# A change to a kernel

A Trainium2 kernel in Tile. Each change is traced through the code before it is run; then its result is given, and at the end why.

## The inputs

From the reference program:

~~~python
D_MODEL = 1024
BATCH = 1
SEQ = 256
DEPTH = 1
POOL_WIDTH = D_MODEL // 2
POOL_WINDOWS = (2, 4, 8, 16)
POOL_GROUPS = len(POOL_WINDOWS)
POOL_GROUP_DIM = POOL_WIDTH // POOL_GROUPS
HEAD_DIM = 64
ATTN_WIDTH = D_MODEL - POOL_WIDTH
ATTN_HEADS = ATTN_WIDTH // HEAD_DIM
MIX_WIDTH = POOL_WIDTH + ATTN_WIDTH
MOBA_BLOCK = 256
MOBA_TOPK = 3
Q_CHUNK = 128
ROPE_THETA = 10000.0
MEM_LEN = 256
XATTN_HEADS = 4
XATTN_HEAD_DIM = D_MODEL // XATTN_HEADS
D_FF = 2816
CONV_WIDTH = 3
EPS = 1e-6
kernel_name = 'hybrid_pool_moba_xattn_convffn'
_drawn_inputs = setup_inputs
def setup_inputs(seed: int = 0) -> dict:
    key = jax.random.key(seed)
    ks = jax.random.split(key, 24)
    f32 = jnp.float32
    def nrm(k, shape, scale):
        return jax.random.normal(k, shape, f32) * scale
    def gain(k, shape):
        return 1.0 + 0.1 * jax.random.normal(k, shape, f32)
    L = DEPTH
    return {
        'x': jax.random.normal(ks[0], (BATCH, SEQ, D_MODEL), f32),
        'mem': jax.random.normal(ks[1], (BATCH, MEM_LEN, D_MODEL), f32),
        'norm_mix_g': gain(ks[2], (L, D_MODEL)),
        'w_in': nrm(ks[3], (L, D_MODEL, POOL_WIDTH + 3 * ATTN_WIDTH), D_MODEL ** -0.5),
        'pool_w': nrm(ks[4], (L, POOL_GROUPS, POOL_GROUP_DIM, POOL_GROUP_DIM), POOL_GROUP_DIM ** -0.5),
        'pool_scale': gain(ks[5], (L, POOL_WIDTH)),
        'q_norm_g': gain(ks[6], (L, HEAD_DIM)),
        'k_norm_g': gain(ks[7], (L, HEAD_DIM)),
        'w_out': nrm(ks[8], (L, MIX_WIDTH, D_MODEL), MIX_WIDTH ** -0.5),
        'norm_xattn_g': gain(ks[9], (L, D_MODEL)),
        'norm_mem_g': gain(ks[10], (L, D_MODEL)),
        'w_xq': nrm(ks[11], (L, D_MODEL, D_MODEL), D_MODEL ** -0.5),
        'w_xkv': nrm(ks[12], (L, D_MODEL, 2 * D_MODEL), D_MODEL ** -0.5),
        'xq_norm_g': gain(ks[13], (L, XATTN_HEAD_DIM)),
        'xk_norm_g': gain(ks[14], (L, XATTN_HEAD_DIM)),
        'w_xo': nrm(ks[15], (L, D_MODEL, D_MODEL), D_MODEL ** -0.5),
        'norm_ffn_g': gain(ks[16], (L, D_MODEL)),
        'w_up': nrm(ks[17], (L, D_MODEL, 2 * D_FF), D_MODEL ** -0.5),
        'conv_w': nrm(ks[18], (L, CONV_WIDTH, 2 * D_FF), CONV_WIDTH ** -0.5),
        'conv_b': nrm(ks[19], (L, 2 * D_FF), 0.01),
        'w_down': nrm(ks[20], (L, D_FF, D_MODEL), D_FF ** -0.5),
    }
def setup_inputs(seed=0):
    import zlib
    import numpy as np
    out = dict(_drawn_inputs(seed))
    spreads = {}
    factors = {'q_norm_g': 4.457,
     'k_norm_g': 4.672,
     'norm_xattn_g': 5.819,
     'norm_mem_g': 4.079,
     'xq_norm_g': 5.522,
     'xk_norm_g': 5.912,
     'conv_b': 28.457,
     'norm_ffn_g': 2.77}
    for name, (base, spread) in spreads.items():
        noise = np.random.default_rng([zlib.crc32(name.encode()), seed]).standard_normal(out[name].shape)
        drawn = base * np.exp(spread * noise) if base else spread * noise
        out[name] = __import__('jax').numpy.asarray(drawn.astype(out[name].dtype))
    for name, factor in factors.items():
        out[name] = (out[name] * factor).astype(out[name].dtype)
    return out
~~~

## The kernel

This version passes the check below.

~~~python
from contextlib import ExitStack
import numpy as np
import concourse.bass as bass
import concourse.tile as tile
from concourse import mybir
from concourse._compat import with_exitstack
F32 = mybir.dt.float32
F32R = mybir.dt.float32r
I32 = mybir.dt.int32
AF = mybir.ActivationFunctionType
ALU = mybir.AluOpType
AX = mybir.AxisListType
P = 128
D = 1024
S = 256
KT = D // P
TT = S // P
DFF = 2816
NFF = DFF // P
HEADS = 8
HD = 64
XH = 4
XD = 256
WINDOWS = (2, 4, 8, 16)
EPS = 1e-6
UNIT = 1024
NEG = -float(2.0 ** 100)
LOOK = 4
LOOKS = [4, 4, 4, 4, 2, 3, 4, 2, 4, 4, 4, 1]
HOLD = [3, 1, 0]
RAW = 3
MISC = 8
FIRST = 4
WAIT_MEAN = [0]
WAIT_STAT = [2, 22, 8, 0, 0, 30, 14, 1]
WAIT_ROPE = [6, 6, 0, 0]
WAIT_QK = [12, 14, 11, 25, 0, 2]
WAIT_V = [2, 10]
WAIT_MEM = [2, 2, 5]
LATE_MEM = 6
MEM_TICKS = 2
WAIT_SCORE = [5, 4, 0, 9, 1, 6, 3, 1, 3, 5]
WAIT_ATTN = [0, 15, 1, 2, 2, 0, 0]
WAIT_POOL = [0, 8, 0, 7, 1, 5, 2, 2, 0]
WAIT_KEY = [0, 8, 7, 2, 0, 13, 5]
WAIT_R1 = [5]
WAIT_X = [3, 0, 0, 0, 10, 0, 6, 13, 8]
WAIT_VALUE = [32]
WAIT_R2 = [6, 7, 0, 0, 1]
WAIT_LOW = [2]
WAIT_UP = [6, 4, 5, 7, 9, 8]
WAIT_LAST = [0, 1, 2, 1, 2, 1]
WAIT_NEXT = WAIT_UP[:4] + [5, 4]
N_LAST = 3
SCALED = 3
ON_ACT = ("x", "m", "1")
WIDE_FIRST = {26: (0, 1), 34: (), 50: (0, 1), 58: (), 102: ()}
WARM = 8
C_GMIX, C_X = 0, KT
FIRST_X = [0] + [C_X + k * S for k in (1, 2, 4, 6, 8)]
FIRST_W = [0, 512, 1024, 1536, 2048]
C_GMEM, C_GX, C_GFFN = (C_X + KT * S + 8 * i for i in range(3))
C_GXQ = C_GFFN + KT
C_GXK, C_PS = C_GXQ + 2, C_GXQ + 4
C_CW = C_PS + 4
C_CB = C_CW + 3 * 2 * NFF
C_SCAL = C_CB + 2 * NFF
T_ID, T_MASK = 0, 128
T_COS, T_SIN = 384, 512
T_GQ, T_GQS, T_GK, T_GKS = 640, 704, 768, 832
T_CNT = 896
T_COLS = 960
@with_exitstack
def block_kernel(ctx: ExitStack, tc: tile.TileContext, wpack: bass.AP, xpack: bass.AP, scal: bass.AP,
                 memT: bass.AP, table: bass.AP, out: bass.AP):
    nc = tc.nc
    pe, act, dve, pool = nc.tensor, nc.scalar, nc.vector, nc.gpsimd
    const = ctx.enter_context(tc.tile_pool(name="const", bufs=1))
    wring = ctx.enter_context(tc.tile_pool(name="wring", bufs=1))
    pairs = ctx.enter_context(tc.tile_pool(name="pairs", bufs=4))
    temps = ctx.enter_context(tc.tile_pool(name="temps", bufs=1))
    small = ctx.enter_context(tc.tile_pool(name="small", bufs=1))
    psum = ctx.enter_context(tc.tile_pool(name="psum", bufs=1, space=bass.MemoryType.PSUM))
    ctx.enter_context(tc.manual_schedule())
    turn = [0]
    def bank():
        turn[0] += 1
        return psum.tile([P, 512], F32, name=f"bank{turn[0]}", tag="bank", bufs=8)
    def t2(name, dtype=F32):
        return temps.tile([P, 512], dtype, name=name, tag="t2", bufs=19)
    def t1(name):
        return temps.tile([P, S], F32, name=name, tag="t1", bufs=8)
    def pair(name, cols=KT * S):
        return pairs.tile([P, 2 * cols], F32R, name=name, tag="pair", bufs=4)
    def sm(name, n, dtype=F32):
        return small.tile([P, n], dtype, name=name)
    jobs = []
    def go(gen):
        job = [gen, True]
        jobs.append(job)
        step(job)
        return job
    def step(job):
        if next(job[0], jobs) is jobs:
            job[1] = False
    def tick():
        for job in list(jobs):
            if job[1]:
                step(job)
            if not job[1]:
                jobs.remove(job)
    def finish(*which):
        while any(job[1] for job in which):
            tick()
    def wait(n):
        for _ in range(n):
            yield
    def after(*which):
        while any(job[1] for job in which):
            yield
    sc = const.tile([P, C_SCAL], F32, name="sc")
    resid = sc[:, C_X:C_X + KT * S].rearrange("p (k s) -> p k s", k=KT)
    tab = const.tile([P, T_COLS], F32, name="tab")
    ident = tab[:, T_ID:T_ID + P]
    raw = {}
    split = {}
    n_units = wpack.shape[0] * 2
    next_load = [0]
    next_split = [0]
    look = [LOOKS[0]]
    def block(flat, lo, hi):
        return flat[P * lo:P * hi].rearrange("(p n) -> p n", p=P)
    def load_chunk(c, cuts=(0, 2 * UNIT), queue=nc.sync):
        raw[c] = wring.tile([P, 2 * UNIT], F32, name=f"raw{c}", tag="raw", bufs=RAW)
        for lo, hi in zip(cuts, cuts[1:]):
            load_part(c, lo, hi, queue)
        next_load[0] = c + 1
    def load_part(c, lo, hi, queue=nc.sync):
        src = wpack[c, :, lo:hi]
        if c == 0:
            src = block(wpack[c].rearrange("p n -> (p n)"), lo, hi)
        queue.dma_start(raw[c][:, lo:hi], src)
    def loads_to(c):
        while next_load[0] <= min(c, n_units // 2 - 1):
            load_chunk(next_load[0])
            if next_load[0] in side_loads:
                side_loads[next_load[0]]()
    low_done = set()
    misc = {}
    maskr = const.tile([P, 6 * P], F32R, name="maskr")
    maskr6 = maskr.rearrange("p (a s) -> p a s", a=6)
    def unit(u):
        c, i = divmod(u, 2)
        return raw[c][:, i * UNIT:(i + 1) * UNIT]
    def split_h(u, r=slice(0, UNIT), copy=act.copy):
        if u // 2 == MISC:
            for j in range(2 * (u % 2), 2 * (u % 2) + 2):
                misc[j] = maskr[:, 2 * P:] if j == 2 else t2(f"misc{j}", F32R)
                act.copy(misc[j], unit(u)[:, 512 * (j % 2):512 * (j % 2) + 512])
            return
        if u not in split:
            split[u] = [wring.tile([P, UNIT], F32R, name=f"wh{u}", tag="wh", bufs=LOOK + 3), None]
        copy(split[u][0][:, r], unit(u)[:, r])
    def split_l(u, r=slice(0, UNIT)):
        if u // 2 == MISC:
            if u % 2 == 1:
                misc["l"] = t2("misc_l", F32R)
                dve.tensor_tensor(misc["l"], unit(u)[:, 512:], misc[3].bitcast(F32), op=ALU.subtract)
            return
        if split[u][1] is None:
            split[u][1] = wring.tile([P, UNIT], F32R, name=f"wl{u}", tag="wl", bufs=LOOK + 2)
        h, l = split[u]
        dve.tensor_tensor(l[:, r], unit(u)[:, r], h[:, r].bitcast(F32), op=ALU.subtract)
    def need(u):
        while next_split[0] <= min(u + look[0] + 1, n_units):
            v = next_split[0]
            if v < n_units:
                loads_to(v // 2 + RAW - 1)
                split_h(v)
            if v > FIRST and v - 1 not in low_done:
                split_l(v - 1)
            next_split[0] += 1
        return split.get(u)
    cnt = [0]
    def rsqrt(x, n, quick=False):
        cnt[0] += 1
        y, t = sm(f"rs{cnt[0]}y", n), sm(f"rs{cnt[0]}t", n)
        dve.tensor_scalar(y.bitcast(I32), x.bitcast(I32), -0.5, float(0x5F3759DF), op0=ALU.mult, op1=ALU.add)
        for _ in range(3):
            if quick:
                dve.tensor_tensor(t, y, y, op=ALU.mult)
                dve.scalar_tensor_tensor(t, t, -0.5, x, op0=ALU.mult, op1=ALU.mult)
                dve.scalar_tensor_tensor(y, t, 1.5, y, op0=ALU.add, op1=ALU.mult)
                continue
            pool.tensor_tensor(t, y, y, op=ALU.mult)
            pool.tensor_tensor(t, t, x, op=ALU.mult)
            pool.tensor_scalar(t, t, -0.5, 1.5, op0=ALU.mult, op1=ALU.add)
            pool.tensor_tensor(y, t, y, op=ALU.mult)
        return y
    def head_scale(name, ss, n, width, small_eps):
        x = sm(name, TT * n)
        for tt in range(TT):
            c = slice(tt * n, (tt + 1) * n)
            dve.tensor_scalar(x[:, c], ss[:, c], 1.0 / width, col(small_eps, tt), op0=ALU.mult, op1=ALU.add)
        return rsqrt(x, TT * n)
    def part_h(h, src, scale=None):
        if scale is None:
            act.copy(h, src)
        else:
            act.activation(h, src, AF.Copy, scale=scale)
    def part_l(l, src, h, scale=None):
        if scale is None:
            dve.tensor_tensor(l, src, h.bitcast(F32), op=ALU.subtract)
        else:
            dve.scalar_tensor_tensor(l, src, scale, h.bitcast(F32), op0=ALU.mult, op1=ALU.subtract)
    def evac_split(h, l, src, scale=None):
        part_h(h, src, scale)
        part_l(l, src, h, scale)
    def three(o, stat, mov, start, stop):
        pe.matmul(o, stat[0], mov[0], start=start, stop=False)
        pe.matmul(o, stat[0], mov[1], start=False, stop=False)
        pe.matmul(o, stat[1], mov[0], start=False, stop=stop)
    def both(b, stat, mov, start, stop, wide_first):
        n = mov.shape[1] // 2
        if start and wide_first:
            pe.matmul(b, stat[0], mov, start=True, stop=False)
            pe.matmul(b[:, 0:n], stat[1], mov[:, 0:n], start=False, stop=False)
        else:
            pe.matmul(b[:, 0:n], stat[1], mov[:, 0:n], start=start, stop=False, skip_group_check=not wide_first)
            pe.matmul(b, stat[0], mov, start=False, stop=stop, skip_group_check=not wide_first)
    def col(t, c):
        return t[:, c:c + 1]
    def tiles(t, *dims):
        names = " ".join("abc"[:len(dims) - 1])
        sizes = dict(zip("abc", dims[:-1]))
        v = t.rearrange(f"p ({names} z s) -> p z {names} s", z=2, **sizes)
        return v[:, 0], v[:, 1], t.rearrange(f"p ({names} w) -> p {names} w", **sizes)
    rows = {}
    def row_mean(acc, name):
        b = bank()
        for tt in range(TT):
            r = slice(tt * P, (tt + 1) * P)
            pe.transpose(b[:, r], acc[:, r], ident)
        yield from wait(WAIT_MEAN[0])
        v = sm("v" + name, TT)
        if name in ON_ACT:
            for tt in range(TT):
                r = slice(tt * P, (tt + 1) * P)
                act.activation(b[:, r], b[:, r], AF.Copy, accum_out=col(v, tt))
        else:
            dve.tensor_reduce(v, b[:, 0:S].rearrange("p (t d) -> p t d", t=TT), axis=AX.X, op=ALU.add)
        (pool if name in ON_ACT else dve).tensor_scalar(v, v, 1.0 / D, EPS, op0=ALU.mult, op1=ALU.add)
        return v
    def times_eps(v, name):
        e = sm("e" + name, TT)
        pool.tensor_scalar(e, v, EPS, None, op0=ALU.mult)
        return e
    def row_stat(name, src):
        yield from wait(WAIT_STAT[3 if name == "x" else 4])
        acc = t1("acc" + name)
        for k in range(KT):
            if k == 0:
                act.activation(acc, src(k), AF.Square)
            else:
                sq = t1(f"sq{name}{k}")
                act.activation(sq, src(k), AF.Square)
                pool.tensor_tensor(acc, sq, acc, op=ALU.add)
            yield from wait(WAIT_STAT[7 if name == "x" else 0])
        yield from wait(WAIT_STAT[1 if name == "x" else 6])
        v = yield from row_mean(acc, name)
        rows["e" + name] = times_eps(v, name)
        yield from wait(WAIT_STAT[2 if name == "x" else 5])
        rows[name] = rsqrt(v, TT)
    def load_mem():
        rows["mT"] = [t2(f"mraw{i}") for i in range(4)]
        for i in range(4):
            nc.sync.dma_start(rows["mT"][i], memT[:, 512 * i:512 * (i + 1)])
    def mem_tile(k):
        return rows["mT"][k // 2][:, (k % 2) * S:(k % 2 + 1) * S]
    side_loads = {5: load_mem}
    def load_x(lo, hi):
        r = slice(C_X + lo * S if lo else 0, C_X + hi * S)
        nc.sync.dma_start(sc[:, r], block(xpack, r.start, r.stop))
    idle = nc.const_aps.tensor(0.0, (P, P), F32)
    warm = bank()
    for _ in range(WARM):
        pe.matmul(warm[:, 0:P], idle, idle, start=True, stop=True)
    load_x(0, 1)
    load_chunk(0, (0, 512), nc.scalar)
    load_part(0, 512, 1024, nc.scalar)
    load_x(1, 2)
    load_part(0, 1024, 1536)
    load_x(2, 4)
    load_part(0, 1536, 2048)
    load_x(4, 6)
    load_chunk(1, (0, 1024))
    load_x(6, 8)
    load_part(1, 1024, 2048)
    load_chunk(2, (0, 1024, 2048))
    nc.sync.dma_start(tab, table)
    nc.sync.dma_start(sc[:, C_GMEM:], scal)
    xgv = tiles(pair("xg"), KT, S)
    def first_splits():
        for k in range(KT):
            r = slice(k % 2 * 512, k % 2 * 512 + 512)
            if k == 2:
                split_h(k // 2, r)
            part_h(xgv[0][:, k], resid[:, k], col(sc, C_GMIX + k))
            if k != 2:
                split_h(k // 2, r, dve.tensor_copy if k == 0 else act.copy)
            part_l(xgv[1][:, k], resid[:, k], xgv[0][:, k], col(sc, C_GMIX + k))
            split_l(k // 2, r)
        next_split[0] = FIRST
    first_splits()
    def a_chunk(u0, actv, bk, *first):
        for k in range(KT):
            if k == LATE_MEM:
                finish(*first)
            w = need(u0 + k // 2)
            wv = [t[:, (k % 2) * 512:(k % 2) * 512 + 512] for t in w]
            a = [[t[:, k, tt * P:(tt + 1) * P] for t in actv[:2]] for tt in range(TT)]
            for tt in range(TT):
                pe.matmul(bk[tt], a[tt][0], wv[0], start=k == 0, stop=False)
            for tt in range(TT):
                pe.matmul(bk[tt], a[tt][1], wv[0], start=False, stop=False)
            tick()
            for tt in range(TT):
                pe.matmul(bk[tt], a[tt][0], wv[1], start=False, stop=k == KT - 1)
            tick()
    identr = const.tile([P, P], F32R, name="identr")
    rope_t = {}
    ggx = sm("ggx", 2)
    def rope_table(n, g, gs):
        t = const.tile([P, 2, TT, HD], F32, name="rope" + n)
        for j, (c, gg) in enumerate(((T_COS, g), (T_SIN, gs))):
            dve.tensor_tensor(t[:, j], tab[:, c:c + 2 * HD].rearrange("p (t d) -> p t d", t=TT),
                              tab[:, None, gg:gg + HD].to_broadcast([P, TT, HD]), op=ALU.mult)
        rope_t[n] = t
    def late_constants():
        act.copy(identr, ident)
        act.copy(maskr[:, 0:2 * P], tab[:, T_MASK:T_MASK + 2 * P])
        pool.tensor_tensor(ggx, sc[:, C_GXQ:C_GXQ + 2], sc[:, C_GXK:C_GXK + 2], op=ALU.mult)
    ssq = {n: sm("ss" + n, TT * HEADS) for n in "qk"}
    roped = {}
    qkT = {}
    sp, sneg = sm("sp", TT * HEADS), sm("sneg", TT * HEADS)
    def rope(n, tt, b):
        m1, m2, sq = t2(f"m1{n}{tt}"), t2(f"m2{n}{tt}"), t2(f"sq{n}{tt}")
        b4 = b.rearrange("p (h g d) -> p h g d", h=HEADS, g=2)
        m24 = m2.rearrange("p (h g d) -> p h g d", h=HEADS, g=2)
        tv = rope_t[n][:, 1, tt].rearrange("p (g d) -> p g d", g=2)
        t1b = rope_t[n][:, 0, tt][:, None, :].to_broadcast([P, HEADS, HD])
        act.activation(sq, b, AF.Square)
        dve.tensor_tensor(m1.rearrange("p (h d) -> p h d", h=HEADS), b.rearrange("p (h d) -> p h d", h=HEADS),
                          t1b, op=ALU.mult)
        yield
        for g in range(2):
            dve.tensor_tensor(m24[:, :, g], b4[:, :, 1 - g],
                              tv[:, g][:, None, :].to_broadcast([P, HEADS, HD // 2]), op=ALU.mult)
        yield
        dve.tensor_tensor(m1, m1, m2, op=ALU.add)
        roped[n, tt] = m1
        yield
        dve.tensor_reduce(ssq[n][:, tt * HEADS:(tt + 1) * HEADS], sq.rearrange("p (h d) -> p h d", h=HEADS),
                          axis=AX.X, op=ALU.add)
        yield
    def qk_job(n, bks):
        if n == "k":
            rope_table("k", T_GK, T_GKS)
        halves = [rope(n, tt, bks[tt]) for tt in range(TT)]
        for stage in range(4):
            for half in halves:
                next(half)
            if n == "k" and stage == 1:
                rope_table("q", T_GQ, T_GQS)
            yield from wait(WAIT_ROPE[stage])
        while "ex" not in rows:
            yield
        s = head_scale("h" + n, ssq[n], HEADS, HD, rows["ex"])
        if n == "q":
            pool.tensor_scalar(sp, s, HD ** -0.5, None, op0=ALU.mult)
            pool.tensor_scalar(sneg, s, -(HD ** -0.5), None, op0=ALU.mult)
        else:
            yield from wait(WAIT_QK[2])
            for tt in range(TT):
                sv = s[:, tt * HEADS:(tt + 1) * HEADS]
                kr = roped["k", tt].rearrange("p (h d) -> p h d", h=HEADS)
                dve.tensor_tensor(kr, kr, sv[:, :, None].to_broadcast([P, HEADS, HD]), op=ALU.mult)
        yield from wait(WAIT_QK[0 if n == "q" else 1])
        qkT[n] = qk[:, j_of[n] * 4 * S:(j_of[n] + 1) * 4 * S].rearrange("p (j s) -> p j s", j=4)
        bts = []
        for tt in range(TT):
            b = bank()
            for j in range(4):
                pe.transpose(b[:, j * P:(j + 1) * P], roped[n, tt][:, j * P:(j + 1) * P], ident)
            bts.append(b.rearrange("p (j s) -> p j s", j=4))
        yield from wait(WAIT_QK[4])
        for tt in range(TT):
            act.copy(qkT[n][:, :, tt * P:(tt + 1) * P], bts[tt])
        yield from wait(WAIT_QK[5])
    qk = pairs.tile([P, KT * S], F32, name="qkT", tag="pair", bufs=4)
    j_of = {"q": 0, "k": 1}
    def stat_job():
        yield from row_stat("x", lambda k: resid[:, k])
        late_constants()
    stat_x = go(stat_job())
    bk = [bank(), bank()]
    a_chunk(0, xgv, bk)
    job_k = go(qk_job("k", bk))
    bq = [bank(), bank()]
    look[0] = LOOKS[1]
    a_chunk(4, xgv, bq)
    job_q = go(qk_job("q", bq))
    bv = [bank(), bank()]
    look[0] = LOOKS[2]
    a_chunk(8, xgv, bv)
    vself = [t2(f"v{tt}") for tt in range(TT)]
    def v_job():
        yield from wait(WAIT_V[1])
        for tt in range(TT):
            act.activation(vself[tt], bv[tt], AF.Copy, scale=col(rows["x"], tt))
            yield from wait(WAIT_V[0])
    mgv = None
    def mem_job():
        yield from wait(WAIT_MEM[1])
        for k in range(KT):
            r = mem_tile(k)
            part_h(mgv[0][:, k], r, col(sc, C_GMEM + k))
            yield from wait(WAIT_MEM[2 if k == LATE_MEM else 0])
            part_l(mgv[1][:, k], r, mgv[0][:, k], col(sc, C_GMEM + k))
    mgv = tiles(pair("mg"), KT, S)
    job_v = go(v_job())
    job_m = go(mem_job())
    stat_m = go(row_stat("m", mem_tile))
    sums, recs, mxs, nbs = (sm(n, TT * HEADS) for n in ("sums", "recs", "mxs", "nbs"))
    pt0 = {}
    pt1 = {}
    def scores(groups):
        out = []
        for tt, h0 in groups:
            n = 4 if tt == 0 else 2
            out.append([bank().rearrange("p (h k) -> p h k", h=n) for _ in range(2)])
        for (tt, h0), bs in zip(groups, out):
            for b in bs if tt == 1 else []:
                n, w = b.shape[1], b.shape[2]
                pe.matmul(b[:, :, w - P:], identr, maskr[:, None, P:2 * P].to_broadcast([P, n, P]), start=True,
                          stop=False, skip_group_check=True)
        for (tt, h0), bs in zip(groups, out):
            n, w = bs[0].shape[1], bs[0].shape[2]
            def product(i, r, **flags):
                for j in range(2):
                    h = h0 + 2 * i + j
                    d = slice(HD * j, HD * (j + 1))
                    pe.matmul(bs[j][:, i, r], qkT["q"][d, h // 2, tt * P:(tt + 1) * P], qkT["k"][d, h // 2, r],
                              **flags)
            if tt == 1:
                for i in range(n):
                    product(i, slice(0, P), start=False, stop=False, skip_group_check=True)
            for i in range(n):
                if tt == 1:
                    product(i, slice(w - P, w), start=False, stop=i == n - 1, skip_group_check=True)
                else:
                    product(i, slice(w - P, w), start=True, stop=True)
        return out
    def score_job(tt, h0, bb):
        n = 4 if tt == 0 else 2
        yield from wait(WAIT_SCORE[6 if tt else 0])
        c = slice(tt * HEADS + h0, tt * HEADS + h0 + 2 * n - 1, 2)
        if tt == 0:
            dve.tensor_tensor(bb, bb, tab[:, None, T_MASK + P:T_MASK + 2 * P].to_broadcast([P, n, P]), op=ALU.add)
        dve.tensor_reduce(mxs[:, c], bb, axis=AX.X, op=ALU.max)
        if tt == 0:
            yield from wait(WAIT_SCORE[7])
        dve.tensor_tensor(nbs[:, c], mxs[:, c], sneg[:, c], op=ALU.mult)
        yield from wait(WAIT_SCORE[1 if tt else 8 + h0])
        p = t2(f"p{tt}{h0}")
        pv = p.rearrange("p (h k) -> p h k", h=n)
        for j in range(n):
            cc = tt * HEADS + h0 + 2 * j
            act.activation(pv[:, j], bb[:, j], AF.Exp, bias=col(nbs, cc), scale=col(sp, cc), accum_out=col(sums, cc))
        yield from wait(WAIT_SCORE[2])
        dve.reciprocal(recs[:, c], sums[:, c])
        for j in range(n):
            dve.tensor_scalar(pv[:, j], pv[:, j], col(recs, tt * HEADS + h0 + 2 * j), None, op0=ALU.mult)
        yield from wait(WAIT_SCORE[3])
        b = bank()
        for j in range(n):
            for ks in range(tt + 1):
                i = j * (tt + 1) + ks
                pe.transpose(b[:, i * P:(i + 1) * P], pv[:, j, ks * P:(ks + 1) * P], ident)
        yield from wait(WAIT_SCORE[4])
        if tt == 0:
            bb = b.rearrange("p (a h q) -> p a h q", a=2, h=2)
            for a in range(2):
                pt0[h0, a] = t2(f"pt0_{h0}{a}")
                act.copy(pt0[h0, a].rearrange("p (h q) -> p h q", h=2)[:, :, 0:P], bb[:, a])
        else:
            bb = b.rearrange("p (h k q) -> p h k q", h=2, k=2)
            act.copy(pt0[h0 % 2, h0 // 4].rearrange("p (h q) -> p h q", h=2)[:, :, P:], bb[:, :, 0])
            if h0 < 4:
                pt1[h0] = t2(f"pt1_{h0}")
            act.copy(pt1[h0 % 2].rearrange("p (h q) -> p h q", h=4)[:, h0 // 4 * 2:h0 // 4 * 2 + 2], bb[:, :, 1])
        yield from wait(WAIT_SCORE[5])
    cat = []
    def attn_job():
        yield from after(job_q, job_k)
        js = []
        pauses = iter(WAIT_ATTN)
        for groups in [(0, 0)], [(1, 0), (1, 4)]:
            for (tt, h0), bs in zip(groups, scores(groups)):
                for i in range(2):
                    js.append(go(score_job(tt, h0 + i, bs[i])))
                    yield from wait(next(pauses))
        yield from after(job_v, *js)
        for j in range(4):
            b = bank()
            for part in range(3):
                for i in range(2):
                    h = 2 * j + i
                    o = b[HD * i:HD * (i + 1), 0:S]
                    v = [t[:, h * HD:(h + 1) * HD] for t in vself]
                    p0 = pt0[i, j // 2][:, j % 2 * S:(j % 2 + 1) * S]
                    if part == 0:
                        pe.matmul(o[:, :P], v[0], p0[:, :P], start=True, stop=True)
                    elif part == 1:
                        pe.matmul(o[:, P:], v[0], p0[:, P:], start=True, stop=False)
                    else:
                        pe.matmul(o[:, P:], v[1], pt1[i][:, j * P:(j + 1) * P], start=False, stop=True)
            yield from wait(WAIT_ATTN[6])
            evac_split(cat[0][:, 4 + j], cat[1][:, 4 + j], b[:, 0:S])
    job_attn = go(attn_job())
    bu = [bank(), bank()]
    look[0] = LOOKS[3]
    a_chunk(12, xgv, bu)
    cat = tiles(pair("cat"), KT, S)
    def pool_job():
        yield from wait(WAIT_POOL[8])
        rct = [t2(f"rct{i}") for i in range(2)]
        for g, w in enumerate(WINDOWS):
            r = rct[g // 2][:, g % 2 * S:(g % 2 + 1) * S]
            pool.memset(r[:, 16:], 1.0 / w)
            pool.tensor_copy(r[:, 0:16], tab[:, T_CNT + 16 * g:T_CNT + 16 * g + 16])
        us = []
        for tt in range(TT):
            us.append((t2(f"uh{tt}", F32R), t2(f"ul{tt}", F32R)))
            part_h(us[tt][0], bu[tt], col(rows["x"], tt))
        yield from wait(WAIT_POOL[0])
        for tt in range(TT):
            part_l(us[tt][1], bu[tt], us[tt][0], col(rows["x"], tt))
        yield from wait(WAIT_POOL[1])
        bp = []
        for g2 in range(2):
            b = bank()
            for i in range(2):
                g = 2 * g2 + i
                o = b[:, i * S:(i + 1) * S].rearrange("p (a s) -> p a s", a=2)
                c = slice(g * P, (g + 1) * P)
                b0 = misc[g2][:, i * S:(i + 1) * S].rearrange("p (a s) -> p a s", a=2)
                b1 = maskr6[:, 0:g + 3:g + 2]
                pe.matmul(o, us[0][0][:, c], b0, start=True, stop=False)
                pe.matmul(o, us[0][1][:, c], b0, start=False, stop=False)
                pe.matmul(o, us[1][0][:, c], b1, start=False, stop=False)
                pe.matmul(o, us[1][1][:, c], b1, start=False, stop=True)
            yield from wait(WAIT_POOL[2])
            pf, ph, pl = t2(f"pf{g2}"), t2(f"poolh{g2}", F32R), t2(f"pooll{g2}", F32R)
            dve.tensor_tensor(pf, b, rct[g2], op=ALU.mult)
            yield from wait(WAIT_POOL[3])
            act.copy(ph, pf)
            yield from wait(WAIT_POOL[4])
            dve.tensor_tensor(pl, pf, ph.bitcast(F32), op=ALU.subtract)
            bp.append((ph, pl))
        yield from wait(WAIT_POOL[5])
        for g2 in range(2):
            b = bank()
            for i in range(2):
                g = 2 * g2 + i
                w = [misc[3][:, g * P:(g + 1) * P], misc["l"][:, g * P:(g + 1) * P]]
                three(b[:, i * S:(i + 1) * S], w, [t[:, i * S:(i + 1) * S] for t in bp[g2]], True, True)
            yield from wait(WAIT_POOL[6])
            for i in range(2):
                g = 2 * g2 + i
                evac_split(cat[0][:, g], cat[1][:, g], b[:, i * S:(i + 1) * S], col(sc, C_PS + g))
        yield from wait(WAIT_POOL[7])
    job_pool = go(pool_job())
    kn = {}
    kxv = None
    ssk = [sm(f"ssk{c}", TT * 2) for c in range(2)]
    def key_job(c, bks):
        while "em" not in rows:
            yield
        yield from wait(WAIT_KEY[6])
        for mt in range(TT):
            kn[c, mt] = t2(f"kn{c}{mt}")
            for i in range(2):
                act.activation(kn[c, mt][:, i * XD:(i + 1) * XD], bks[mt][:, i * XD:(i + 1) * XD], AF.Square,
                               accum_out=col(ssk[c], 2 * mt + i))
        yield from wait(WAIT_KEY[0])
        y = head_scale(f"hm{c}", ssk[c], 2, XD, rows["em"])
        yield from wait(WAIT_KEY[1])
        for mt in range(TT):
            for i in range(2):
                r = slice(i * XD, (i + 1) * XD)
                dve.tensor_scalar(kn[c, mt][:, r], bks[mt][:, r], col(y, 2 * mt + i), None, op0=ALU.mult)
            yield from wait(WAIT_KEY[2])
        for i in range(2):
            h = 2 * c + i
            yield from wait(WAIT_KEY[3])
            b = bank()
            for dd in range(2):
                for mt in range(TT):
                    pe.transpose(b[:, (dd * 2 + mt) * P:(dd * 2 + mt + 1) * P],
                                 kn[c, mt][:, i * XD + dd * P:i * XD + (dd + 1) * P], ident)
            bb = b.rearrange("p (d s) -> p d s", d=2)
            yield from wait(WAIT_KEY[4])
            part_h(kxv[0][:, 2 * h:2 * h + 2], bb)
            yield from wait(WAIT_KEY[5])
            part_l(kxv[1][:, 2 * h:2 * h + 2], bb, kxv[0][:, 2 * h:2 * h + 2])
    for _ in range(MEM_TICKS):
        tick()
    bk0 = [bank(), bank()]
    look[0] = LOOKS[4]
    a_chunk(18, mgv, bk0, job_m)
    finish(job_k)
    kxv = tiles(pair("kx"), KT, S)
    job_key0 = go(key_job(0, bk0))
    bk1 = [bank(), bank()]
    look[0] = LOOKS[5]
    a_chunk(22, mgv, bk1)
    job_key = go(key_job(1, bk1))
    finish(job_attn, job_pool)
    halves = [0]
    def b_tile(u0, f, blocks, b, mov, ks=None):
        wide_first = f in WIDE_FIRST[u0]
        for k in ks or range(blocks):
            i = f * blocks + k
            w = need(u0 + i // 8)
            wv = [t[:, (i % 8) * P:(i % 8 + 1) * P] for t in w]
            both(b, wv, mov(k), k == 0, k == blocks - 1, wide_first)
            halves[0] += 1
            if halves[0] % 2 == 0 and k < blocks - 1:
                tick()
    def resid_stage(u0, actv, gain, name, phase, held, ahead=None):
        hv = tiles(pair(name), KT, S)
        acc = t1(name + "_acc")
        def empty(f, b):
            for z in range(2):
                dve.tensor_tensor(resid[:, f], b[:, z * S:(z + 1) * S], resid[:, f], op=ALU.add)
            g = col(sc, gain + f)
            part_h(hv[0][:, f], resid[:, f], g)
            if f == 0:
                act.activation(acc, resid[:, f], AF.Square)
            else:
                sq = t1(f"{name}_sq{f}")
                act.activation(sq, resid[:, f], AF.Square)
                pool.tensor_tensor(acc, sq, acc, op=ALU.add)
            if f < KT - 1:
                yield from wait(WAIT_LOW[0])
            elif ahead is not None:
                low_done.add(ahead)
                split_l(ahead, slice(0, UNIT // 2))
            part_l(hv[1][:, f], resid[:, f], hv[0][:, f], g)
            if f == KT - 1 and ahead is not None:
                split_l(ahead, slice(UNIT // 2, UNIT))
        for f in range(KT):
            b = bank()
            look[0] = HOLD[2] if f >= KT - HOLD[held] else LOOKS[phase]
            b_tile(u0, f, KT, b, lambda k: actv[2][:, k])
            go(empty(f, b))
            tick()
        look[0] = LOOKS[phase + 1]
        return hv, acc
    h1, acc1 = resid_stage(26, cat, C_GX, "h1", 6, 0, 35)
    xqv = tiles(pair("xq"), KT, S)
    sqp = {}
    r1 = []
    ptv = []
    def r1_job():
        yield from wait(WAIT_R1[0])
        r1.append(times_eps((yield from row_mean(acc1, "1")), "1"))
    job_r1 = []
    def x_job(hp):
        hs = (2 * hp, 2 * hp + 1)
        yield from after(job_key0, job_key, *job_r1)
        bs = [bank() for _ in range(TT)]
        for tt in range(TT):
            for i, h in enumerate(hs):
                o = bs[tt][:, i * XD:(i + 1) * XD]
                for dd in range(2):
                    q = [t[:, 2 * h + dd, tt * P:(tt + 1) * P] for t in xqv[:2]]
                    three(o, q, [t[:, 2 * h + dd] for t in kxv[:2]], dd == 0, dd == 1)
            if tt == 0:
                b = bank()
                b4 = b.rearrange("p (a s) -> p a s", a=2 * TT)
                for t in range(TT):
                    for i, h in enumerate(hs):
                        pe.transpose(b4[:, 2 * t + i], sqp[h][:, t * P:(t + 1) * P], ident)
            yield from wait(WAIT_X[0])
            if tt == 0:
                ssx = sm(f"ssx{hp}", 2 * TT)
                dve.tensor_reduce(ssx, b4, axis=AX.X, op=ALU.add)
                s2 = head_scale(f"hx{hp}", ssx, 2, XD, r1[0])
                pool.tensor_scalar(s2, s2, XD ** -0.5, None, op0=ALU.mult)
        pvs = []
        mx, nb, sums2, rec = (sm(f"{n}{hp}", 2 * TT) for n in ("xmx", "xnb", "xsum", "xrec"))
        for tt in range(TT):
            bb = bs[tt].rearrange("p (h k) -> p h k", h=2)
            c = slice(2 * tt, 2 * tt + 2)
            dve.tensor_reduce(mx[:, c], bb, axis=AX.X, op=ALU.max)
            dve.scalar_tensor_tensor(nb[:, c], mx[:, c], -1.0, s2[:, c], op0=ALU.mult, op1=ALU.mult)
            yield from wait(WAIT_X[1])
            pv = t2(f"xp{hp}{tt}").rearrange("p (h k) -> p h k", h=2)
            for j in range(2):
                cc = 2 * tt + j
                act.activation(pv[:, j], bb[:, j], AF.Exp, bias=col(nb, cc), scale=col(s2, cc),
                               accum_out=col(sums2, cc))
            pvs.append(pv)
        yield from wait(WAIT_X[2])
        for tt in range(TT):
            c = slice(2 * tt, 2 * tt + 2)
            dve.reciprocal(rec[:, c], sums2[:, c])
            for j in range(2):
                dve.tensor_scalar(pvs[tt][:, j], pvs[tt][:, j], col(rec, 2 * tt + j), None, op0=ALU.mult)
            yield from wait(WAIT_X[3])
        yield from wait(WAIT_X[4])
        if not ptv:
            ptv.extend(tiles(pair("xpt"), XH, TT, S))
        for j, h in enumerate(hs):
            b = bank()
            bb = b.rearrange("p (m q) -> p m q", m=TT)
            for mt in range(TT):
                for tt in range(TT):
                    pe.transpose(bb[:, mt, tt * P:(tt + 1) * P], pvs[tt][:, j, mt * P:(mt + 1) * P], ident)
            yield from wait(WAIT_X[5])
            part_h(ptv[0][:, h], bb)
            yield from wait(WAIT_X[6])
            part_l(ptv[1][:, h], bb, ptv[0][:, h])
        yield from wait(WAIT_X[7])
    def xq_empty(f, b):
        q = t1(f"xq{f}")
        act.copy(q, b[:, S:])
        dve.tensor_tensor(q, b[:, 0:S], q, op=ALU.add)
        g = col(ggx, f % 2)
        part_h(xqv[0][:, f], q, g)
        sq = t1(f"xsq{f}")
        act.activation(sq, q, AF.Square)
        if f % 2 == 0:
            sqp[f // 2] = sq
        else:
            pool.tensor_tensor(sqp[f // 2], sq, sqp[f // 2], op=ALU.add)
        if f < KT - 1:
            yield from wait(WAIT_LOW[0])
        part_l(xqv[1][:, f], q, xqv[0][:, f], g)
    jobs_x = []
    for f in range(KT):
        b = bank()
        b_tile(34, f, KT, b, lambda k: h1[2][:, k])
        if f == 0:
            job_r1.append(go(r1_job()))
        go(xq_empty(f, b))
        tick()
        if f % 4 == 3:
            def x_start(hp):
                yield from wait(WAIT_X[8])
                yield from x_job(hp)
            jobs_x.append(go(x_start(f // 4)))
    vxv = None
    def value_job(c, bks):
        for mt in range(TT):
            o = [t[:, mt, c * 512:(c + 1) * 512] for t in vxv[:2]]
            part_h(o[0], bks[mt], col(rows["m"], mt))
            part_l(o[1], bks[mt], o[0], col(rows["m"], mt))
        yield from wait(WAIT_VALUE[0])
    bv0 = [bank(), bank()]
    look[0] = LOOKS[8]
    a_chunk(42, mgv, bv0)
    vxv = tiles(pair("vx"), TT, XH * XD)
    go(value_job(0, bv0))
    bv1 = [bank(), bank()]
    a_chunk(46, mgv, bv1)
    oxv = tiles(pair("ox"), KT, S)
    finish(*jobs_x)
    go(value_job(1, bv1))
    for h in range(XH):
        b = bank()
        for dd in range(2):
            o = b[:, dd * S:(dd + 1) * S]
            for mt in range(TT):
                v = [t[:, mt, h * XD + dd * P:h * XD + (dd + 1) * P] for t in vxv[:2]]
                three(o, v, [t[:, h, mt] for t in ptv[:2]], mt == 0, mt == TT - 1)
        evac_split(oxv[0][:, 2 * h:2 * h + 2], oxv[1][:, 2 * h:2 * h + 2], b.rearrange("p (d s) -> p d s", d=2))
    h2, acc2 = resid_stage(50, oxv, C_GFFN, "h2", 9, 1)
    r2b = const.tile([P, S], F32, name="r2b")
    hs2 = None
    r2_ready = []
    acts = []
    def r2_job():
        yield from wait(WAIT_R2[0])
        v2 = yield from row_mean(acc2, "2")
        r2 = rsqrt(v2, TT, True)
        yield from wait(WAIT_R2[1])
        b = bank()
        for tt in range(TT):
            pe.transpose(b[:, tt * P:(tt + 1) * P], col(r2, tt).to_broadcast([P, P]), ident)
        yield from wait(WAIT_R2[2])
        dve.tensor_copy(r2b, b[:, 0:S])
        r2_ready.append(True)
        yield from wait(WAIT_R2[3])
        ts = []
        for j in range(KT // 2):
            ts.append(t2(f"hs{j}").rearrange("p (k s) -> p k s", k=2))
            for k in range(2):
                dve.scalar_tensor_tensor(ts[j][:, k], resid[:, 2 * j + k], col(sc, C_GFFN + 2 * j + k), r2b,
                                         op0=ALU.mult, op1=ALU.mult)
            part_h(hs2[0][:, 2 * j:2 * j + 2], ts[j])
        yield from wait(WAIT_R2[4])
        for j in range(KT // 2):
            part_l(hs2[1][:, 2 * j:2 * j + 2], ts[j], hs2[0][:, 2 * j:2 * j + 2])
    def up_half(o, b):
        act.copy(o, b[:, S:])
        yield from wait(WAIT_LOW[0])
        dve.tensor_tensor(o, b[:, 0:S], o, op=ALU.add)
    def up_job(i, src, scaled):
        pause = WAIT_LAST if i >= NFF - N_LAST else WAIT_NEXT if i == NFF - N_LAST - 1 else WAIT_UP
        yield from wait(WAIT_LOW[0])
        if not scaled:
            while not r2_ready:
                yield
            src2 = src.rearrange("p (g s) -> p g s", g=2)
            dve.tensor_tensor(src2, src2, r2b[:, None, :].to_broadcast([P, 2, S]), op=ALU.mult)
        y = t2(f"y{i}")
        for g in range(2):
            f = i + g * NFF
            act.activation(y[:, g * S:(g + 1) * S], src[:, g * S:(g + 1) * S], AF.Identity, bias=col(sc, C_CB + f),
                           scale=col(sc, C_CW + 2 * 2 * NFF + f))
        yield from wait(pause[1])
        for j in (1, 2):
            for g in range(2):
                f = i + g * NFF
                uu, yy = src[:, g * S:(g + 1) * S], y[:, g * S:(g + 1) * S]
                dve.scalar_tensor_tensor(yy[:, j:], uu[:, :S - j], col(sc, C_CW + (2 - j) * 2 * NFF + f), yy[:, j:],
                                         op0=ALU.mult, op1=ALU.add)
        yield from wait(pause[2])
        sg = t2(f"sg{i}")
        act.activation(sg[:, 0:S], y[:, 0:S], AF.Silu)
        yield from wait(pause[3])
        dve.tensor_tensor(sg[:, S:], sg[:, 0:S], y[:, S:], op=ALU.mult)
        yield from wait(pause[4])
        h, l = (t[:, i % 8] for t in acts[i // 8][:2])
        part_h(h, sg[:, S:])
        yield from wait(pause[5])
        part_l(l, sg[:, S:], h)
    job_r2 = []
    jobs_up = []
    look[0] = LOOKS[10]
    for i in range(NFF):
        up = t2(f"up{i}")
        if i == 0:
            hs2 = tiles(pair("hs2"), KT, S)
            job_r2.append(go(r2_job()))
        scaled = i >= SCALED
        hv = hs2 if scaled else h2
        if i == SCALED:
            finish(job_r2[0])
        for g in range(2):
            b = bank()
            b_tile(58, 2 * i + g, KT, b, lambda k: hv[2][:, k])
            go(up_half(up[:, g * S:(g + 1) * S], b))
            if g == 0:
                tick()
        if i % 8 == 0:
            acts.append(tiles(pair(f"act{i // 8}"), KT, S))
        jobs_up.append(go(up_job(i, up, scaled)))
        tick()
    def act_tile(k):
        finish(jobs_up[k])
        return acts[k // 8][2][:, k % 8]
    look[0] = LOOKS[11]
    def halves_of(bks, stat, mov, start, stop):
        for b, r in zip(bks, (slice(0, P // 2), slice(P // 2, P))):
            pe.matmul(b, stat[r], mov[r], start=start, stop=stop, skip_group_check=True)
    def down_tile(f, bks, ks):
        for k in ks:
            i = f * NFF + k
            h, l = [t[:, (i % 8) * P:(i % 8 + 1) * P] for t in need(102 + i // 8)]
            mov = act_tile(k)
            halves_of([b[:, 0:S] for b in bks], l, mov[:, 0:S], k == 0, False)
            halves_of(bks, h, mov, False, k == NFF - 1)
            halves[0] += 1
            if halves[0] % 2 == 0 and k < NFF - 1:
                tick()
    first = [[bank(), bank()] for _ in range(2)]
    for ks in range(NFF - N_LAST), range(NFF - N_LAST, NFF):
        for f in range(2):
            down_tile(f, first[f], ks)
    for f in range(KT):
        bks = first[f] if f < 2 else [bank(), bank()]
        last = []
        if f == KT - 1:
            last = [bank(), bank()]
            parts = []
            for k in range(NFF):
                i = f * NFF + k
                parts.append([t[:, i % 8 * P:i % 8 * P + P] for t in need(102 + i // 8)])
            for k in range(NFF):
                halves_of(bks, parts[k][0], act_tile(k), k == 0, k == NFF - 1)
            for k in range(NFF):
                halves_of([b[:, 0:S] for b in last], parts[k][1], act_tile(k)[:, 0:S], k == 0, k == NFF - 1)
        elif f >= 2:
            down_tile(f, bks, range(NFF))
        o = t2(f"o{f}")[:, 0:S]
        prev = resid[:, f]
        for b in [b[:, r] for b in bks for r in (slice(0, S), slice(S, 2 * S))] + [b[:, 0:S] for b in last]:
            dve.tensor_tensor(o, b, prev, op=ALU.add)
            prev = o
        nc.sync.dma_start(out[:, f], o)
def _tiles(w):
    k, f = w.shape
    return w.reshape(k // P, P, f // P, P).transpose(2, 0, 1, 3)
def _pack(inputs, band):
    g = {n: np.asarray(inputs[n])[0] for n in ("w_in", "w_xkv", "w_out", "w_xq", "w_xo", "w_up", "w_down", "pool_w")}
    def rows(w):
        return w.reshape(KT, P, -1).transpose(1, 0, 2).reshape(P, -1)
    def cols(w):
        return _tiles(w).transpose(2, 0, 1, 3).reshape(P, -1)
    wi, kv = g["w_in"], g["w_xkv"]
    up = g["w_up"].reshape(D, 2, NFF, P).transpose(0, 2, 1, 3).reshape(D, 2 * DFF)
    parts = [rows(wi[:, 512 * i:512 * (i + 1)]) for i in (2, 1, 3, 0)]
    parts.append(np.concatenate([band, g["pool_w"].transpose(1, 0, 2).reshape(P, 512)], axis=1))
    parts += [rows(kv[:, 512 * i:512 * (i + 1)]) for i in (0, 1)]
    parts += [cols(g["w_out"]), cols(g["w_xq"])]
    parts += [rows(kv[:, 512 * i:512 * (i + 1)]) for i in (2, 3)]
    parts += [cols(g["w_xo"]), cols(up), cols(g["w_down"])]
    w = np.concatenate(parts, axis=1)
    w = np.ascontiguousarray(w.reshape(P, -1, 2 * UNIT).transpose(1, 0, 2))
    w[0] = _blocks(w[0], FIRST_W).reshape(P, -1)
    return w
def _blocks(a, cuts):
    return np.concatenate([a[:, lo:hi].reshape(-1) for lo, hi in zip(cuts, cuts[1:])])
def _shape_constants():
    t = np.arange(S)
    half = HD // 2
    inv = np.float32(10000.0) ** (-np.arange(half, dtype=np.float32) / np.float32(half))
    ang = t.astype(np.float32)[:, None] * inv[None, :].astype(np.float32)
    cos, sin = np.cos(ang).astype(np.float32), np.sin(ang).astype(np.float32)
    cos2 = np.concatenate([cos, cos], 1).reshape(TT, P, HD).transpose(1, 0, 2).reshape(P, -1)
    sin2 = np.concatenate([-sin, sin], 1).reshape(TT, P, HD).transpose(1, 0, 2).reshape(P, -1)
    mask = np.where(np.arange(P)[None, :] <= np.arange(P)[:, None], 0.0, NEG).astype(np.float32)
    fixed = np.concatenate([np.eye(P, dtype=np.float32), np.zeros((P, P), np.float32), mask, cos2, sin2], 1)
    b0, b1, rc = [], [], []
    for w in WINDOWS:
        n = np.minimum(t + 1, w)
        m = ((t[:, None] <= t[None, :]) & (t[:, None] > t[None, :] - w)).astype(np.float32)
        m[t, t] -= n
        b0.append(m[:P])
        b1.append(m[P:, P:])
        rc.append((np.float32(1.0) / n.astype(np.float32)))
    band = np.concatenate(b0 + b1, 1).astype(np.float32)
    rcnt = np.broadcast_to(np.concatenate([r[:16] for r in rc])[None, :], (P, 64)).astype(np.float32)
    return fixed.astype(np.float32), band, rcnt
def kernel(**inputs):
    import concourse.bacc as _bacc
    from concourse.bass_utils import run_bass_kernel_spmd as _run
    a = {n: np.asarray(v) for n, v in inputs.items()}
    fixed, band, rcnt = _shape_constants()
    def part(v):
        return v.reshape(-1, P).T
    def lay(v):
        return v[0].T.reshape(KT, P, S).transpose(1, 0, 2).reshape(P, KT * S)
    x = np.concatenate([part(a["norm_mix_g"][0]), lay(a["x"])], 1)
    scal = np.concatenate(
        [part(a[n][0]) for n in ("norm_mem_g", "norm_xattn_g", "norm_ffn_g", "xq_norm_g", "xk_norm_g", "pool_scale")]
        + [part(a["conv_w"][0, j]) for j in range(3)] + [part(a["conv_b"][0])], 1)
    def row(v):
        return np.broadcast_to(v[None, :], (P, HD))
    def swap(v):
        return np.concatenate([v[HD // 2:], v[:HD // 2]])
    gq, gk = a["q_norm_g"][0], a["k_norm_g"][0]
    table = np.concatenate([fixed, row(gq), row(swap(gq)), row(gk), row(swap(gk)), rcnt], 1)
    arrays = {
        "wpack": _pack(a, band), "xpack": _blocks(x, FIRST_X), "scal": scal, "memT": lay(a["mem"]), "table": table,
    }
    arrays = {n: np.ascontiguousarray(v) for n, v in arrays.items()}
    nc = _bacc.Bacc("TRN2", target_bir_lowering=False, num_devices=1)
    args = [nc.dram_tensor(n, v.shape, mybir.dt.from_np(v.dtype), kind="ExternalInput").ap() for n, v in arrays.items()]
    args.append(nc.dram_tensor("out", (P, KT, S), F32, kind="ExternalOutput").ap())
    with tile.TileContext(nc) as tc:
        block_kernel(tc, *args)
    r = _run(nc, [arrays], core_ids=[0])
    got = r.results[0]["out"]
    return np.ascontiguousarray(got.transpose(2, 1, 0).reshape(1, S, D))
~~~

## The check

Each version is built for the chip and then run in the instruction-level simulator with its race detector on. The run must end, and the outputs must be finite and agree with the reference within bounds. A version can fail by a data race, a semaphore race, a deadlock, NaN or inf, wrong values, a read of memory that it has not written, or a refusal by the build. The simulator fills memory that was never written with NaN and refuses most reads of bytes that still belong to an earlier tile. Tile gives a tile its slot at its first write; tiles of one tag take their slots in the order in which the code first writes them, while other ready work may be reordered; a deadlock over slots is found when the kernel is built.

## Change 1, to the kernel above

~~~diff
--- before.py
+++ after.py
@@ -888,12 +888,27 @@
             halves[0] += 1
             if halves[0] % 2 == 0 and k < NFF - 1:
                 tick()
-    first = [[bank(), bank()] for _ in range(2)]
+    first = [bank() for _ in range(4)]
+    def turns(ks):
+        for k in ks:
+            hs, ls = [], []
+            for f in range(4):
+                i = 4 * k + f
+                w = need(102 + i // 8)
+                for t, to in zip(w, (hs, ls)):
+                    to.append(t[:, (i % 8) * P:(i % 8 + 1) * P])
+            mov = act_tile(k)
+            for w, n, start, stop in (ls, S, k == 0, False), (hs, 2 * S, False, k == NFF - 1):
+                for f in range(4):
+                    for g, r in (f, slice(0, P // 2)), ((f + 2) % 4, slice(P // 2, P)):
+                        pe.matmul(first[g][:, 0:n], w[g][r], mov[r, 0:n], start=start and f < 2, stop=stop and f >= 2,
+                                  skip_group_check=True)
+            for _ in range(2 if k < NFF - 1 else 1):
+                tick()
     for ks in range(NFF - N_LAST), range(NFF - N_LAST, NFF):
-        for f in range(2):
-            down_tile(f, first[f], ks)
+        turns(ks)
     for f in range(KT):
-        bks = first[f] if f < 2 else [bank(), bank()]
+        bks = [first[f]] if f < 4 else [bank(), bank()]
         last = []
         if f == KT - 1:
             last = [bank(), bank()]
@@ -905,7 +920,7 @@
                 halves_of(bks, parts[k][0], act_tile(k), k == 0, k == NFF - 1)
             for k in range(NFF):
                 halves_of([b[:, 0:S] for b in last], parts[k][1], act_tile(k)[:, 0:S], k == 0, k == NFF - 1)
-        elif f >= 2:
+        elif f >= 4:
             down_tile(f, bks, range(NFF))
         o = t2(f"o{f}")[:, 0:S]
         prev = resid[:, f]
@@ -922,6 +937,9 @@
         return w.reshape(KT, P, -1).transpose(1, 0, 2).reshape(P, -1)
     def cols(w):
         return _tiles(w).transpose(2, 0, 1, 3).reshape(P, -1)
+    def four(w):
+        t = _tiles(w).transpose(2, 0, 1, 3)
+        return np.concatenate([t[:, 0:4].transpose(0, 2, 1, 3).reshape(P, -1), t[:, 4:].reshape(P, -1)], 1)
     wi, kv = g["w_in"], g["w_xkv"]
     up = g["w_up"].reshape(D, 2, NFF, P).transpose(0, 2, 1, 3).reshape(D, 2 * DFF)
     parts = [rows(wi[:, 512 * i:512 * (i + 1)]) for i in (2, 1, 3, 0)]
@@ -929,7 +947,7 @@
     parts += [rows(kv[:, 512 * i:512 * (i + 1)]) for i in (0, 1)]
     parts += [cols(g["w_out"]), cols(g["w_xq"])]
     parts += [rows(kv[:, 512 * i:512 * (i + 1)]) for i in (2, 3)]
-    parts += [cols(g["w_xo"]), cols(up), cols(g["w_down"])]
+    parts += [cols(g["w_xo"]), cols(up), four(g["w_down"])]
     w = np.concatenate(parts, axis=1)
     w = np.ascontiguousarray(w.reshape(P, -1, 2 * UNIT).transpose(1, 0, 2))
     w[0] = _blocks(w[0], FIRST_W).reshape(P, -1)
~~~

### Trace

1. The diff, in order.
 - `first` becomes four PSUM tiles of tag `bank` in a flat list. Before, it was two pairs, so also four tiles.
 - `turns(ks)` is new. Per k it fetches four weight tiles at `i = 4 * k + f`, then issues 8 matmuls with the low weights (n = 256) and 8 with the high weights (n = 512). Each is a 64-row half, and it ends with two ticks, or one at k = 21.
 - The final loop uses `[first[f]]` for f < 4, and `down_tile` runs only for f >= 4.
 - On the host, `four` reorders `w_down`: the first four output tiles are interleaved by k and the rest are unchanged.

2. Packing. `_tiles(w)` has axes (f, k, p, c), and the transpose gives (p, f, k, c) = (128, 8, 22, 128). `t[:, 0:4].transpose(0, 2, 1, 3)` is (p, k, f, c), so tile (k, f) sits at 4k + f, from 0 to 87. The second part starts at 88, and tile (f, k) sits at 88 + 22(f - 4) + k = 22f + k. That equals `i = f * NFF + k` in `down_tile` and in the f = 7 block. The total stays 176 tiles, or 22 units, 102 to 123, so `n_units` is unchanged and `raw` chunks keep their size.

3. Do the four tiles of one k share a unit? At k = 0, i is 0..3 in unit 102. At k = 1, i is 4..7, still 102. At k = 2, i is 8..11 in unit 103. At k = 21, i is 84..87 in unit 112. 4k and 4k+3 always have the same quotient by 8, so `hs` and `ls` come from one `split` entry. `t[:, (i % 8) * P:...]` ends at 1024 at most.

4. Could a held weight slot be recycled? `need(u)` with look 1 splits high parts up to u+2 and low parts up to u+1. `wh` has 7 buffers and `wl` has 6. High part u+2 replaces u-5, whose matmuls are all written earlier, since units are now visited monotonically. On entry the up phase, with look 4, has already split high parts to 106 and low parts to 105, so `need(102)` adds nothing and `need(105)` continues at 107, replacing 100. At f = 4, i = 88 is unit 113, which follows 112. The f = 7 block holds units 121 to 123 as before. No wait cycle over `raw`, `wh` or `wl` appears.

5. Bank slots. After the up loop, is a bank still waiting for its evacuation? For i = 21, g = 0, ticks during g = 1 finish `up_half`. For g = 1 the copy is issued, one tick has passed, and the DVE add comes later, so one bank is pending. `turns` first-writes four banks at k = 0 in the order 0, 2, 1, 3. With eight slots the other seven are already evacuated in the written program, so PE need not wait on the pending add. For f = 4 two more banks are taken; the DVE reads of `first` do not depend on them. No cycle.

6. Activation operands. `mov = act_tile(k)` finishes `jobs_up[k]` before the matmuls are written, so `part_h` and `part_l` precede the reads. Within the view `[2]`, columns 0:256 are high and 256:512 low. Low weights use `mov[r, 0:S]` and high weights use all 512. The products are l·h, h·h and h·l, as before. Each operand pair has the same partitions, 0..63 or 64..127, in F32R.

7. Flags. The order per set is: #0 bank 0 rows low, #1 bank 2 high, #2 bank 1 low, #3 bank 3 high, #4 bank 2 low, #5 bank 0 high, #6 bank 3 low, #7 bank 1 high. `start and f < 2` at k = 0 in the `ls` set is true for #0 to #3, each the first touch of its bank. #4 to #7 have start false and add onto set bits. Could a start in one bank clear another's sum? Each group owns its bank, so no. The first `hs` matmul writes columns 0:512 with start false: 0:256 has the bits set and adds; 256:512 has them cleared by start and overwrites, the rule the Trainium skill's PSUM page gives. The other half then adds. At k = 21, `stop and f >= 2` in `hs` marks #4 to #7, the last touch of banks 2, 0, 3, 1.

8. Do different row tiles write one bank at once? Before the change, `halves_of` gave each half its own bank. Now bank 2 takes high rows at #1 and low rows at #4. The PSUM page states that different row tiles in one bank at the same time collide, and Tile places no semaphore between these two PE writes into one tile. So geometry must separate them. #1 and #3 use the same rows 64..127, so #3 streams after #1. The Trainium skill's TensorE page says matmuls start and end in program order, so #4 starts no earlier than #3, hence behind #1's stream. For bank 0: #0 low then #5 high, with #2 and #4 on the low rows between and #1 and #3 on the high rows. #4 cannot start until #2 has streamed, #2 not until #0, and #5 starts after #4.

9. Set boundaries. Number the next set #8 to #15. Bank 0 goes from #5 (high) to #8 (low): #7 is on the high rows and follows #5, and #8 starts no earlier than #7. Bank 1: #7 high to #10 low; #9 is high and follows #7, so #10 is behind it. Bank 2: #4 low to #9 high; #6 and #8 are low, so #9 follows #8's start, which follows #4. Bank 3: #6 low to #11 high, with #8 and #10 low between. A change of n from 256 to 512 leaves this argument intact, as it uses only order. The same holds from k to k+1. What remains is a checker that demands a semaphore for every cross-row-tile pair; the printed lines do not decide that.

10. Readout. The list comprehension over `[first[f]]` yields columns 0:256 and 256:512. Both row halves are already summed in PSUM, so two adds onto `resid[:, f]` are complete. Before, four adds were needed for two banks. All of the turns' writes precede the DVE reads, which Tile orders by semaphore. `o` has the same tag and count.

11. Weighing. Packing, flags, slots and sums all agree. The riskiest new access is the low and high row halves into one bank, closed by `((f + 2) % 4, slice(P // 2, P))`, which keeps at least one same-row matmul between any two conflicting writes. The forecast is a pass, with residual risk of a bank conflict report.

Verdict before the run: it passes the check (chance of passing: 77 in 100).

### Result

The version failed with a data race.

~~~text
PsumBankConflict: PSUM bank conflict (core 0): PE WRITE(bank135_3633) and the earlier PE WRITE(bank135_3633) both use PSUM bank 4, partitions 0-31, and nothing orders them: the earlier instruction is PE instruction #1748 and engine PE is only synchronized with PE instructions through #1682. PSUM collision: two Tensor Engine matmuls from different row tiles (stationary operands at SBUF partitions 64 and 0, tiling mode 64x128) write the same PSUM bank quadrant (partitions 0-127 and 0-127) without ordering. The PE array runs different row tiles of one tiling mode concurrently; on trn2 this is NRT error 1004 (PSUM_COLLISION) at 4 or more fp32 columns per matmul and silently wrong sums at 1-2 columns.
Prior Instruction I-3636 :  PE Matmult out=[dt.float32@bank135_3633_set:[[512, 128], [1, 256]]] in=[dt.float32r@act0_2322_set+262144:[[4096, 64], [1, 256]], dt.float32r@wl102_3504_set+65792:[[1024, 64], [1, 128]]] start_tensor_calc=True stop_tensor_calc=False tile_size=(64, 128) tile_position=(64, 0) 
Current Instruction I-3639 :  PE Matmult out=[dt.float32@bank135_3633_set:[[512, 128], [1, 256]]] in=[dt.float32r@act0_2322_set:[[4096, 64], [1, 256]], dt.float32r@wl102_3504_set+256:[[1024, 64], [1, 128]]] start_tensor_calc=False stop_tensor_calc=False tile_size=(64, 128) tile_position=(0, 0) 
~~~

## Trying a fix

Both writes go to `bank135`, which is `first[2]`. The prior one, I-3636, reads `mov` from 262144 = 64 * 4096 and `wl102` from 65792 = 64 * 1024 + 256: high rows, tile 2, trace write #1. The current one, I-3639, reads the low rows of that tile, write #4. Only #2 and #3 lie between, with no semaphore; PE is synchronized only through #1682. Step 8 named this pairing, then relied on queue order. The `for g, r` line set it off: it sends both row tiles of every output into one bank, in each low and high set. A repair must give each half its own bank or stop splitting rows. A 128-row matmul keeps one bank, the PSUM sum and the turns. `halves_of` already uses separate banks.

~~~diff
--- before.py
+++ after.py
@@ -901,7 +901,5 @@
             for w, n, start, stop in (ls, S, k == 0, False), (hs, 2 * S, False, k == NFF - 1):
                 for f in range(4):
-                    for g, r in (f, slice(0, P // 2)), ((f + 2) % 4, slice(P // 2, P)):
-                        pe.matmul(first[g][:, 0:n], w[g][r], mov[r, 0:n], start=start and f < 2, stop=stop and f >= 2,
-                                  skip_group_check=True)
+                    pe.matmul(first[f][:, 0:n], w[f], mov[:, 0:n], start=start, stop=stop, skip_group_check=True)
             for _ in range(2 if k < NFF - 1 else 1):
                 tick()
~~~

Each of the four banks now receives only full-row matmuls, so no two row tiles meet in it. The first low write starts its bank; the high write adds on columns 0:256 and overwrites the cleared 256:512, as in `both`. Four banks and two adds per output remain. The switch to `halves_of` at f = 4 reuses banks only after their DVE reads. Remaining risk is a hidden packing or slot fault, which the traced arithmetic makes small. Chance of passing: 93 in 100.

The patched version passed the check.

The pass confirms that full-row matmuls clear the conflict with correct values; the patched version was not run on a chip. It cures the fault and keeps the turns, the packing and one bank for each of the first four outputs, but gives up the staggered half-row pairs. "must give each half its own bank or stop splitting rows" is too narrow: a real wait would also serve. "two adds per output" holds for f < 4 alone.

## Why change 1 failed

The deciding rule stands in the Trainium skill's PSUM page: different row tiles must not write one bank at the same time, and software must synchronize them. For this check, queue order is not enough. Before the change, `zip(bks, ...)` in `halves_of` gave each half its own bank. The page reports error 1004 for such writes at 4 or more fp32 columns, and these write 256 or 512; whether this spacing would harm a chip is unclear and not run.

The trace in hindsight. Step 8 went wrong. It named the exact pair, then assumed "So geometry must separate them" and closed it because "#3 streams after #1". That rests on start order and on streams. The TensorE page says the drain of one matmul overlaps the next, and lets row tiles start about 4 ns apart. It does say that matmuls complete in program order, but no printed line adds a wait between PE matmuls.

Step 9 spread the same argument to every set boundary, then set the decisive rule aside as undecided. Step 11 called the staggering line the closure, although that line makes the conflict.

The printed code offered a clue: `halves_of` gives each half its own bank, and `product` writes `bs[j]` from rows of half j. The recounts of packing, units, flags, slots and operands in steps 2 to 7 and the readout in step 10 hold.

To carry over. When a change makes matmuls from different row tiles of one tiling mode, such as stationary rows 0–63 and 64–127 here, write the same 32-partition quadrant of one PSUM bank, look for a real synchronization between them; other matmuls placed in between do not satisfy the checker.
